# A change to a kernel

A Trainium2 kernel in Tile. Each change is traced through the code before it is run; then its result is given, and at the end why.

## The inputs

From the reference program:

~~~python
D_MODEL = 1024
BATCH = 1
SEQ = 1024
DEPTH = 1
MIX_WIDTH = D_MODEL
M_HEADS = 4
M_HEAD_DIM = (MIX_WIDTH // 2) // M_HEADS
M_WIDTH = M_HEADS * M_HEAD_DIM
CONV_WIDTH = 4
CHUNK = 64
D_HEADS = 4
D_HEAD_DIM = (MIX_WIDTH // 2) // (2 * D_HEADS)
D_WIDTH = D_HEADS * 2 * D_HEAD_DIM
Q_BLOCK = 128
P_HEADS = 8
N_KEYS = 128
N_EXPERTS = N_KEYS * N_KEYS
P_TOPK = 16
P_QUERY_DIM = 256
P_HALF = P_QUERY_DIM // 2
TOKEN_BLOCK = 128
EPS = 1e-6
NEG = -1e30
kernel_name = "hybrid_mlstm_diffattn_peer_block"
_drawn_inputs = setup_inputs
def setup_inputs(seed: int = 0) -> dict:
    key = jax.random.key(seed)
    ks = jax.random.split(key, 24)
    L, D = DEPTH, D_MODEL
    n_in = 4 * M_WIDTH + 2 * M_HEADS + 3 * D_WIDTH
    nrm = lambda k, shape, s: jax.random.normal(k, shape, jnp.float32) * s
    f_bias = jnp.linspace(3.0, 6.0, M_HEADS, dtype=jnp.float32)
    gate_b = jnp.concatenate([
        nrm(ks[7], (L, M_HEADS), 0.1),
        f_bias[None, :] + nrm(ks[8], (L, M_HEADS), 0.1)], axis=-1)
    return {
        "x": nrm(ks[0], (BATCH, SEQ, D), 1.0),
        "c": nrm(ks[1], (BATCH, D), 1.0),
        "ada_w": nrm(ks[2], (L, D, 6 * D), 0.5 * D ** -0.5),
        "ada_b": nrm(ks[3], (L, 6 * D), 0.02),
        "norm1_g": 1.0 + nrm(ks[4], (L, D), 0.02),
        "w_in": nrm(ks[5], (L, D, n_in), D ** -0.5),
        "conv_w": nrm(ks[6], (L, CONV_WIDTH, 2 * M_WIDTH), CONV_WIDTH ** -0.5),
        "conv_b": nrm(ks[9], (L, 2 * M_WIDTH), 0.02),
        "mlstm_gate_b": gate_b,
        "mlstm_norm_g": 1.0 + nrm(ks[10], (L, M_WIDTH), 0.02),
        "lambda_q1": nrm(ks[11], (L, D_HEAD_DIM), 0.1),
        "lambda_k1": nrm(ks[12], (L, D_HEAD_DIM), 0.1),
        "lambda_q2": nrm(ks[13], (L, D_HEAD_DIM), 0.1),
        "lambda_k2": nrm(ks[14], (L, D_HEAD_DIM), 0.1),
        "diff_norm_g": 1.0 + nrm(ks[15], (L, 2 * D_HEAD_DIM), 0.02),
        "w_out": nrm(ks[16], (L, MIX_WIDTH, D), MIX_WIDTH ** -0.5),
        "norm2_g": 1.0 + nrm(ks[17], (L, D), 0.02),
        "peer_w_query": nrm(ks[18], (L, D, P_HEADS * P_QUERY_DIM), D ** -0.5),
        "peer_sub_keys": nrm(ks[19], (L, P_HEADS, 2, N_KEYS, P_HALF), P_HALF ** -0.5),
        "peer_u": nrm(ks[20], (L, N_EXPERTS, D), D ** -0.5),
        "peer_v": nrm(ks[21], (L, N_EXPERTS, D), 0.1),
        "final_g": 1.0 + nrm(ks[22], (D,), 0.02),
    }
def setup_inputs(seed=0):
    import zlib
    import numpy as np
    out = dict(_drawn_inputs(seed))
    spreads = {}
    factors = {'ada_b': 3.179,
     'norm1_g': 8.0,
     'conv_b': 26.708,
     'mlstm_norm_g': 8.0,
     'lambda_q1': 3.076,
     'lambda_k1': 8.0,
     'lambda_q2': 8.0,
     'lambda_k2': 8.0,
     'diff_norm_g': 8.0,
     'norm2_g': 8.0,
     'peer_w_query': 3.554,
     'peer_sub_keys': 3.564,
     'peer_u': 3.933,
     'peer_v': 3.54,
     'final_g': 8.096}
    for name, (base, spread) in spreads.items():
        noise = np.random.default_rng([zlib.crc32(name.encode()), seed]).standard_normal(out[name].shape)
        drawn = base * np.exp(spread * noise) if base else spread * noise
        out[name] = __import__('jax').numpy.asarray(drawn.astype(out[name].dtype))
    for name, factor in factors.items():
        out[name] = (out[name] * factor).astype(out[name].dtype)
    return out
~~~

## The kernel

This version passes the check below. Parts that the changes do not touch are left out, as marked.

~~~python
import math
from contextlib import ExitStack, contextmanager
import concourse.bass as bass
import concourse.tile as tile
from concourse import mybir
from concourse._compat import with_exitstack
F32 = mybir.dt.float32
F32R = mybir.dt.float32r
F16 = mybir.dt.float16
BF16 = mybir.dt.bfloat16
I32 = mybir.dt.int32
U32 = mybir.dt.uint32
U16 = mybir.dt.uint16
AF = mybir.ActivationFunctionType
OP = mybir.AluOpType
# ... lines 16 to 18 left out
P = 128
T = 1024
D = 1024
NC = D // P
EPS = 1e-6
NEG = -1e30
HM = 4
HD = 4
PH = 8
TOPK = 16
LAM0 = 0.8 - 0.6 * math.exp(0.0)
ROWN = [TOPK // (i + 1) for i in range(TOPK)]
ROWS = [sum(ROWN[:i]) for i in range(TOPK)]
NCAND = sum(ROWN)
GROUPS = [2, 2, 2, 2]
DENSE = [2, 3, 4, 5]
GSC = 2.0 ** 14
PG, PU, PD = 100000, 200000, 300000
NBM = max(GROUPS)
# ... lines 38 to 40 left out
def kernel_body(ctx: ExitStack, tc: tile.TileContext, x, c_col, ada_w, ada_b, ada_bc, n1c,
                             w_in, conv_w, conv_b, gate_b, mngc, lq1, lk1, lq2, lk2, dngc, w_out,
                             n2c, n2r, wq, skT, pu, puT, pv, fg, out, dbg=None):
    nc = tc.nc
    pool = lambda name, bufs, **k: ctx.enter_context(tc.tile_pool(name=name, bufs=bufs, **k))
    con = pool("con", 1)
    gat = pool("gat", 1)
    psg = pool("psg", 1, space=PSUM)
    drm = pool("drm", 1, space=DRAM)
    front_ctx = ctx.enter_context(ExitStack())
    fr = front_ctx.enter_context(tc.tile_pool(name="fr", bufs=1))
    psb = front_ctx.enter_context(tc.tile_pool(name="psb", bufs=5, space=PSUM))
    pv3 = pv.rearrange("(i j) d -> i j d", j=P)
    J, JG = 4, 8
    def bank(name):
# ... lines 56 to 62 stand in the diff
    nc.vector.tensor_scalar(ident, jp, 0.0, None, op0=OP.is_equal)
    identb = con.tile([P, P], BF16, name="identb")
    nc.vector.tensor_copy(identb, ident)
    mask_lt = con.tile([P, P], BF16, name="mask_lt")
    nc.vector.tensor_scalar(mask_lt, jp, 0.0, NEG, op0=OP.is_lt, op1=OP.mult)
    mask_gt = con.tile([P, P], BF16, name="mask_gt")
    nc.vector.tensor_scalar(mask_gt, jp, 0.0, NEG, op0=OP.is_gt, op1=OP.mult)
# ... lines 70 to 77 stand in the diff
    nc.gpsimd.iota(iota16, pattern=[[1, TOPK], [0, TOPK]], base=0, channel_multiplier=0,
                   allow_small_or_imprecise_dtypes=True)
    startc = con.tile([P, TOPK, TOPK], F16, name="startc")
    rown = con.tile([P, TOPK, TOPK], F16, name="rown")
    for m in range(TOPK):
        nc.gpsimd.memset(startc[:, m], float(ROWS[m]))
        nc.gpsimd.memset(rown[:, m], float(ROWN[m - 1]) if m else 0.0)
    cc = con.tile([P, NC], F32, name="cc")
    nc.sync.dma_start(cc, c_col)
    sc = con.tile([P, NC], F32, name="sc")
    nc.scalar.activation(sc, cc, AF.Silu)
    adab = con.tile([P, 48], F32, name="adab")
    nc.sync.dma_start(adab, ada_bc)
    n1 = con.tile([P, NC], F32, name="n1")
    nc.sync.dma_start(n1, n1c)
    n2 = con.tile([P, NC], F32, name="n2")
    nc.sync.dma_start(n2, n2c)
    cw = con.tile([P, 8, 4], F32, name="cw")
    nc.sync.dma_start(cw, conv_w)
    cb_ = con.tile([P, 8], F32, name="cb_")
    nc.sync.dma_start(cb_, conv_b)
    gb = con.tile([64, 1], F32, name="gb")
# ... lines 100 to 102 left out
    mng = con.tile([P, HM + HD], F32, name="mng")
    nc.sync.dma_start(mng[:, 0:HM], mngc)
    dng = con.tile([P, 1], F32, name="dng")
    nc.sync.dma_start(dng, dngc)
    for h in range(HD):
        nc.vector.tensor_scalar(mng[:, HM + h:HM + h + 1], dng, 1.0 - LAM0, None, op0=OP.mult)
    lmb = fr.tile([P, 4, 64], F32, tag="t2", name="lmb", bufs=T2)
    for i, l in enumerate((lq1, lk1, lq2, lk2)):
        nc.sync.dma_start(lmb[:, i, :], bcast(l))
    lsum = con.tile([P, 2], F32, name="lsum")
    ljunk = fr.tile([P, 64], F32, tag="t2", name="ljunk", bufs=T2)
# ... lines 114 to 116 left out
    lexp = con.tile([P, 2], F32, name="lexp")
    nc.scalar.activation(lexp, lsum, AF.Exp)
    nlam = con.tile([P, 1], F32, name="nlam")
    nc.vector.tensor_sub(nlam, lexp[:, 1:2], lexp[:, 0:1])
    nc.vector.tensor_scalar(nlam, nlam, -LAM0, None, op0=OP.add)
# ... lines 122 to 128 stand in the diff
            if cb == 0:
                nc.vector.tensor_scalar(tmp, w, sc[:, 0:1], None, op0=OP.mult)
            else:
                nc.vector.scalar_tensor_tensor(tmp, w, sc[:, cb:cb + 1], tmp, op0=OP.mult, op1=OP.add)
            yield
        out.append(tmp)
    def mod_col(g, tmp):
        ps = gbank("ps_mod")
        for j in range(4):
            nc.tensor.matmul(ps[:, 2 * j:2 * j + 2], tmp[:, j * P:(j + 1) * P], ones[:, 0:2], start=True, stop=True)
        nc.vector.tensor_add(modc[:, g * 4:g * 4 + 4], ps[:, 0:8:2], adab[:, g * 4:g * 4 + 4])
    def mod_row(g, tmp, key, mulrow):
        ps = gbank("ps_modr")
        nc.tensor.matmul(ps[0:1], ones[:, 0:1], tmp, start=True, stop=True)
        r = fr.tile([1, 3, 512], F32, tag="t8", name="mrow", bufs=T8)
# ... lines 144 to 146 left out
        if mulrow is not None:
            nc.sync.dma_start(r[:, 2], mulrow[:, h * 512:(h + 1) * 512])
            nc.vector.scalar_tensor_tensor(r[:, 0], r[:, 0], 1.0, r[:, 2], op0=OP.add, op1=OP.mult)
        nc.sync.dma_start(rows_d[key][:, h * 512:(h + 1) * 512], r[:, 0])
    def row_tile(src, name):
        r = fr.tile([P, D], F32, tag="kv", name=name, bufs=KV)
        nc.sync.dma_start(r, bcast(src))
        return r
    B1 = modc[:, 0:8]
    A1 = con.tile([P, NC], F32, name="A1")
    B2 = modc[:, 24:32]
    A2 = con.tile([P, NC], F32, name="A2")
    def mod_first():
        for g in range(4):
            o = []
            for _ in mod_sum(g, o):
# ... lines 163 to 174 left out
    NDB = len(DENSE)
    TS = 16
    G_d = drm.tile([NDB * P // TS, P, P, TS], F32, name="G_d")
    hT_d = drm.tile([P, NC, NDB * P], F32, name="hT_d")
    x1_d = drm.tile([T, D], F32, name="x1_d")
    kd_d = drm.tile([HD, P, T], F32, name="kd_d")
    vd_d = drm.tile([T, 512], F32, name="vd_d")
    h2_d = drm.tile([T, D], F32, name="h2_d")
    Cst = fr.tile([P, HM, 129], F32, name="Cst")
    mst = con.tile([HM, 1], F32, name="mst")
    nc.vector.memset(mst, 0.0)
    hist = con.tile([P, 8, 3], F32, name="hist")
# ... lines 187 to 190 left out
    def rsqrt(r, v, t):
# ... lines 192 to 195 left out
        nc.vector.tensor_scalar(t, t, -0.5, 1.5, op0=OP.mult, op1=OP.add)
        nc.vector.tensor_mul(r, r, t)
    def rms_rstd(src, n, name):
        ms = fr.tile([P, 1], F32, tag="ms", name="ms", bufs=4)
        junk = fr.tile([P, D], BF16, tag="t2", name="junk", bufs=T2)
        nc.scalar.activation(junk[:, :n], src, AF.Square, accum_out=ms)
        nc.vector.tensor_scalar(ms, ms, 1.0 / n, EPS, op0=OP.mult, op1=OP.add)
        sq = fr.tile([P, 1], F32, tag="sq", name="sq", bufs=4)
        r = fr.tile([P, 1], F32, tag="rstd", name=name, bufs=4)
        rsqrt(r, ms, sq)
        return r
    def split(hi, lo, full):
        nc.vector.tensor_copy(hi, full)
        nc.gpsimd.tensor_tensor(lo, full, hi, op=OP.subtract)
    def to_T(rows, nb, c, scale, bias, hT, spill=None):
# ... lines 211 to 223 stand in the diff
        nc.sync.dma_start(w, src)
        ws = fr.tile([P, 2, 512], F32R, tag="ws", name="ws", bufs=WS)
        nc.scalar.activation(ws[:, 0], w, AF.Copy)
        wcnt[0] += 1
        if wcnt[0] % WSPL == 0:
# ... lines 229 to 232 left out
    def pair(ps, n):
        return ps[:, :2 * n].rearrange("p (f n) -> p f n", f=2)
    PASSES = ((0, 0), (1, 0), (0, 1))
    def proj(wsrc, col, hT, nb, mode, evac):
        n = nb * P
        m = 4 if mode == "T" else nb
        acc = [bank("ps_pj") for _ in range(2)]
        out = [acc[f // 2][:, f % 2 * n:f % 2 * n + n] for f in range(4)] if mode == "T" else acc
        for kb in range(NC):
            ws = wsplit(wsrc[kb * P:(kb + 1) * P, col:col + 512])
            next(background[0], None)
            for f in range(m):
                for i, (a, b) in enumerate(PASSES):
                    st, sp = kb == 0 and i == 0, kb == NC - 1 and i == 2
                    if mode == "T":
                        st, sp = st and f % 2 == 0, sp and f % 2 == 1
                        nc.tensor.matmul(out[f], ws[:, a, f * P:(f + 1) * P], hT[:, b, kb, :n], start=st, stop=sp)
                    else:
                        nc.tensor.matmul(out[f], hT[:, b, kb, f * P:(f + 1) * P], ws[:, a], start=st, stop=sp)
        for f in range(2):
            evac(f, acc[f])
    wg = fr.tile([P, NC, 40], F32, tag="t2", name="wg", bufs=T2)
    nc.vector.memset(wg, 0.0)
    wgs = fr.tile([P, 2, NC, 40], F32R, name="wgs")
    with nc.allow_non_contiguous_dma(reason="eight gate columns"):
        nc.sync.dma_start(wg[:, :, 0:HM], w_in[:, 2048:2052].rearrange("(kb p) j -> p kb j", p=P))
        nc.sync.dma_start(wg[:, :, 32:32 + HM], w_in[:, 2052:2056].rearrange("(kb p) j -> p kb j", p=P))
    split(wgs[:, 0], wgs[:, 1], wg)
    def mlstm_rows(hT, nb):
        n = nb * P
        ps = bank("ps_gate")
        for kb in range(NC):
            for i, (a, b) in enumerate(PASSES):
                nc.tensor.matmul(ps[0:40, :n], wgs[:, a, kb], hT[:, b, kb, :n],
                                 start=kb == 0 and i == 0, stop=kb == NC - 1 and i == 2)
        ab = fr.tile([HM, 2, NBM * P], F32, tag="gab", name="gab")
        gs = fr.tile([HM, 5, NBM * P], F32, tag="t8", name="gs", bufs=T8)
        a_, b_ = ab[:, 0, :n], ab[:, 1, :n]
        ig, z, u, e0, d = (gs[:, i, :n] for i in range(5))
        nc.scalar.activation(ig, ps[0:HM, :n], AF.Identity, bias=gb[0:HM])
        nc.scalar.activation(z, ps[32:32 + HM, :n], AF.Identity, bias=gb[32:32 + HM])
        nc.scalar.activation(u, z, AF.Abs)
        nc.scalar.activation(e0, u, AF.Exp, scale=-1.0)
        nc.scalar.activation(u, e0, AF.Identity, bias=ones[0:HM, 0:1])
        nc.vector.scalar_tensor_tensor(d, u, -1.0, e0, op0=OP.add, op1=OP.subtract)
        nc.scalar.activation(u, u, AF.Ln)
        nc.vector.scalar_tensor_tensor(z, z, 0.0, d, op0=OP.min, op1=OP.add)
        nc.vector.tensor_sub(z, z, u)
        for b in range(nb):
            s = slice(b * P, (b + 1) * P)
            nc.vector.tensor_tensor_scan(b_[:, s], sel1, z[:, s], 0.0, op0=OP.mult, op1=OP.add)
        nc.vector.tensor_sub(a_, ig, b_)
        return a_, b_
    KS = P ** -0.5
    def mlstm_chunk(first, b, a_, b_, qT, kT, v, mo, mix):
        s = slice(b * P, (b + 1) * P)
        M = fr.tile([HM, P], F32, tag="M", name="M", bufs=2)
        nc.vector.tensor_tensor_scan(M, a_[:, s], a_[:, s], mst[:, 0:1], op0=OP.max, op1=OP.max)
        R = Rst[b % 2]
        nc.vector.tensor_copy(R[0:HM], a_[:, s])
# ... lines 293 to 300 stand in the diff
        nc.vector.tensor_scalar(dg, ident[0:HM, 0:HM], dgm[:, 0:1], None, op0=OP.mult)
        nc.vector.tensor_add(mst, b_[:, b * P + P - 1:b * P + P], M[:, P - 1:P])
        ps = bank("ps_R")
        nc.tensor.transpose(ps[:, 0:P], R, ident)
        if not first:
            nc.tensor.matmul(ps[:, P:P + HM], ones[0:HM, :], dg, start=True, stop=True)
        acol = fr.tile([P, HM], F32, tag="acol", name="acol", bufs=2)
        nc.vector.tensor_copy(acol, ps[:, 0:HM])
        ex = fr.tile([P, P], F32, tag="ex", name="ex", bufs=2)
        ne = P + HM if not first else P
        nc.scalar.activation(ex[:, 0:ne - 32], ps[:, 32:ne], AF.Exp)
        inter, enm, wsc, dec = ex[:, 0:HM], ex[:, 32:32 + HM], ex[:, 64:64 + HM], ex[:, 96:96 + HM]
# ... lines 313 to 319 stand in the diff
            nc.scalar.activation(Dw[:, h * P:(h + 1) * P], pb[:, h * P:(h + 1) * P], AF.Exp, bias=acol[:, h:h + 1])
        p2 = bank("ps_sc")
        for h in range(HM):
            nc.tensor.matmul(p2[:, h * P:(h + 1) * P], kT[:, h, s], qT[:, h, s], start=True, stop=True)
        nc.vector.scalar_tensor_tensor(Dw, p2, KS, Dw, op0=OP.mult, op1=OP.mult)
        yield
        num = fr.tile([P, HM, 129], F32, tag="t2", name="num", bufs=T2)
        for hh in range(2):
# ... lines 328 to 333 left out
            else:
                p4 = bank("ps_qc")
                for j in range(2):
                    h = 2 * hh + j
                    nc.tensor.matmul(p4[:, j * 129:j * 129 + 129], qT[:, h, s], Cst[:, h, :], start=True, stop=True)
                    nc.scalar.activation(num[:, h], p4[:, j * 129:j * 129 + 129], AF.Copy, scale=inter[:, h:h + 1])
                nc.vector.tensor_add(num[:, 2 * hh:2 * hh + 2], p3[:, 0:258].rearrange("p (j e) -> p j e", j=2),
                                     num[:, 2 * hh:2 * hh + 2])
        yield
        p5 = bank("ps_kt")
        for h in range(HM):
            nc.tensor.transpose(p5[:, h * P:(h + 1) * P], kT[:, h, s], ident)
        kw = fr.tile([P, 512], F32, tag="t2", name="kw", bufs=T2)
# ... lines 347 to 349 left out
        for hh in range(2):
# ... lines 351 to 354 left out
            for j in range(2):
# ... lines 356 to 358 left out
                else:
                    nc.vector.scalar_tensor_tensor(Cst[:, h, :], Cst[:, h, :], dec[:, h:h + 1],
                                                   p6[:, j * 129:j * 129 + 129], op0=OP.mult, op1=OP.add)
        yield
# ... lines 363 to 367 left out
        hm = fr.tile([P, HM, P], F32, tag="t2", name="hm", bufs=T2)
        nc.vector.tensor_mul(hm, num[:, :, 0:128], dn[:, 1, :, None].to_broadcast([P, HM, P]))
        ms = fr.tile([P, HM], F32, tag="hms", name="hms", bufs=2)
        for h in range(HM):
            nc.vector.scalar_tensor_tensor(num[:, h, 0:128], hm[:, h], 1.0, hm[:, h], op0=OP.mult, op1=OP.mult,
                                           accum_out=ms[:, h:h + 1])
        nc.vector.tensor_scalar(ms, ms, 1.0 / P, EPS, op0=OP.mult, op1=OP.add)
# ... lines 375 to 381 stand in the diff
        pass
    def att_heads(t0, nb, dq, mix):
        ms = fr.tile([P, NBM, HD], F32, tag="ams", name="ams", bufs=1)
        units = []
        for h in range(HD):
            for b in range(nb):
                u = Unit()
                u.h, u.b, u.i, u.end = h, b, t0 + b, t0 + nb
                u.dq, u.mix, u.ms, u.first, u.units = dq, mix, ms, b == 0, units
                units.append(u)
        return units, ms
    def att_load(u):
        kT = fr.tile([P, T], F32, tag="kv", name="akT", bufs=KV)
        nc.sync.dma_start(kT[:, :u.end * P], kd_d[u.h, :, 0:u.end * P])
        vh = fr.tile([P, 8, P], F32, tag="kv", name="avh", bufs=KV)
        nc.sync.dma_start(vh[:, :u.end], vd_d[0:u.end * P, u.h * P:(u.h + 1) * P].rearrange("(s p) e -> p s e", p=P))
        for w in u.units:
            if w.h == u.h:
                w.kT, w.vh = kT, vh
    def att_S(u):
# ... lines 402 to 407 left out
        e = fr.tile([P, 2, T], F32, tag="t8", name="ae", bufs=T8)
        st = fr.tile([P, 2, 8], F32, tag="ast", name="ast", bufs=3)
        for p in range(2):
            S = []
            for j, (s0, wd) in enumerate(parts):
                ps = bank("ps_S")
                last = j == npt - 1
                nc.tensor.matmul(ps[:, :wd], u.dq[p * 64:(p + 1) * 64, h, b * P:(b + 1) * P],
# ... lines 416 to 419 left out
                S.append(ps)
# ... lines 421 to 423 left out
            for j, (s0, wd) in enumerate(parts):
                nc.scalar.activation(e[:, p, s0:s0 + wd], S[j][:, :wd], AF.Exp, scale=SCL, bias=st[:, p, 2:3],
# ... lines 426 to 430 left out
        nc.scalar.activation(e[:, 0, :w], e[:, 0, :w], AF.Copy, scale=st[:, 0, 6:7])
        nc.vector.scalar_tensor_tensor(e[:, 0, :w], e[:, 1, :w], st[:, 1, 7:8], e[:, 0, :w], op0=OP.mult, op1=OP.add)
        u.e = e
    def att_V(u):
        h, b, i, e = u.h, u.b, u.i, u.e
        po = bank("ps_o")
        for s0 in range(0, i + 1, 4):
            m = min(4, i + 1 - s0)
# ... lines 439 to 449 stand in the diff
    def att_end(nb, mix, ms):
        nc.vector.tensor_scalar(ms[:, :nb], ms[:, :nb], 1.0 / P, EPS, op0=OP.mult, op1=OP.add)
# ... lines 452 to 494 stand in the diff
                nc.vector.tensor_scalar(cv[:, :n], pre[:, f, 0:n], cw[:, g, 0:1], None, op0=OP.mult)
# ... lines 496 to 516 stand in the diff
        for k in range(len(units)):
            if k + 1 < len(units):
                att_S(units[k + 1])
            next(steps, None)
            att_V(units[k])
            if k % 2:
# ... lines 523 to 576 stand in the diff
        nc.vector.match_replace(tmp, vals[:, 0:8], src, NEG * 3e8)
        nc.vector.max(vals[:, 8:16], tmp)
        nc.vector.max_index(idx[:, 8:16], vals[:, 8:16], tmp)
    def route(sv, si, dense):
        cand = fr.tile([P, PH, NCAND], F32, tag="cand", name="cand", bufs=1)
        v4 = sv.rearrange("p (h two) k -> p h two k", two=2)
        s0, s1 = v4[:, :, 0], v4[:, :, 1]
        for i0, ni in ((0, 1), (1, 1), (2, 1), (3, 1), (4, 1), (5, 3), (8, 8)):
            w = ROWN[i0]
            dst = cand[:, :, ROWS[i0]:ROWS[i0] + ni * w].rearrange("p h (i j) -> p h i j", j=w)
            nc.vector.tensor_tensor(dst, s0[:, :, i0:i0 + ni, None].to_broadcast([P, PH, ni, w]),
                                    s1[:, :, None, 0:w].to_broadcast([P, PH, ni, w]), op=OP.add)
        fv = fr.tile([P, PH, TOPK], F32, tag="fv", name="fv", bufs=2)
        fp = fr.tile([P, PH, TOPK], U32, tag="fp", name="fp", bufs=2)
        c2 = fr.tile([P, NCAND], F32, tag="c2", name="c2", bufs=2)
        for h in range(PH):
            top16(fv[:, h], fp[:, h], cand[:, h], c2)
        KK = PH * TOPK
        pos = fr.tile([P, PH, TOPK], F16, tag="pos", name="pos", bufs=1)
        nc.vector.tensor_copy(pos, fp)
        sf = fr.tile([P, PH, TOPK], F16, tag="sf", name="sf", bufs=1)
        ds = fr.tile([P, 2, PH, TOPK], F16, tag="ds", name="ds", bufs=1)
        si4 = si.rearrange("p (h two) k -> p two h k", two=2)
        nc.vector.tensor_copy(sf, si4[:, 0])
        nc.vector.tensor_copy(ds, si4)
        nc.vector.tensor_tensor(ds[:, 0, :, 1:], sf[:, :, 1:], sf[:, :, :TOPK - 1], op=OP.subtract)
        tab = fr.tile([P, 2, PH, TOPK, TOPK], F16, tag="t8", name="tab", bufs=T8)
        big = fr.tile([P, 2, PH, TOPK, TOPK], F16, tag="t8", name="big", bufs=T8)
        for i in range(2):
            nc.scalar.activation(tab[:, i], ds[:, i, :, :, None].to_broadcast([P, PH, TOPK, TOPK]), AF.Copy)
        over = lambda c: c[:, None].to_broadcast([P, PH, TOPK, TOPK])
        each = lambda v: v[:, :, None, :].to_broadcast([P, PH, TOPK, TOPK])
        ge, pr = big[:, 0], big[:, 1]
        ii = fr.tile([P, 2, KK], F32, tag="ii", name="ii", bufs=2)
        iv = ii.rearrange("p two (h k) -> p two h k", h=PH)
        jj = fr.tile([P, PH, TOPK], F16, tag="jj", name="jj", bufs=1)
# ... lines 613 to 616 left out
        nc.vector.tensor_tensor(ge, each(pos), over(startc), op=OP.is_ge)
        nc.vector.tensor_tensor(pr, ge, tab[:, 0], op=OP.mult)
        total(iv[:, 0])
        nc.vector.tensor_tensor(pr, ge, over(rown), op=OP.mult)
        total(jj)
        nc.vector.tensor_sub(jj, pos, jj)
        nc.vector.tensor_tensor(pr, each(jj), over(iota16), op=OP.is_equal)
        nc.vector.tensor_tensor(pr, pr, tab[:, 1], op=OP.mult)
        total(iv[:, 1])
        g = (fr if dense else gat).tile([P, PH, TOPK], F32, tag="g", name="g", bufs=2 if dense else 4)
        nc.vector.tensor_tensor(g, fv, fv[:, :, 0:1].to_broadcast([P, PH, TOPK]), op=OP.subtract)
        nc.scalar.activation(g, g, AF.Exp)
        zz = fr.tile([P, PH], F32, tag="zz", name="zz", bufs=2)
        nc.vector.tensor_reduce(zz, g, axis=AX, op=OP.add)
        nc.vector.reciprocal(zz, zz)
        nc.vector.tensor_tensor(g, g, zz[:, :, None].to_broadcast([P, PH, TOPK]), op=OP.mult)
        return ii, g
    SR, SL = 4, 160
# ... lines 635 to 641 stand in the diff
        ei = gat.tile([P, P], I32, tag="ei", name="ei", bufs=4)
        nc.vector.tensor_copy(ei, ef)
        ps = gbank("ps_ei")
        nc.tensor.transpose(ps[:, :P], ef, ident)
        eT = gat.tile([P, P], I32, tag="eT", name="eT", bufs=4)
        nc.vector.tensor_copy(eT, ps[:, :P])
        return ei, eT
    class Block:
        pass
    def g_start(tb, ei, eT, g):
        o = Block()
        o.tb, o.ei, o.eT, o.g = tb, ei, eT, g
        return o
    def g_u(o, k):
        if k == 0:
            o.h2 = gat.tile([P, D], F32, tag="grow", name="h2r", bufs=2)
            nc.sync.dma_start(o.h2, h2_d[o.tb * P:(o.tb + 1) * P, :])
            o.z = gat.tile([P, P], F32, tag="z", name="z", bufs=2)
        u = gat.tile([P, D], F32, tag="gx", name="gu", bufs=GB)
        nc.gpsimd.indirect_dma_start(out=u, out_offset=None, in_=pu,
                                     in_offset=bass.IndirectOffsetOnAxis(ap=o.ei[:, k:k + 1], axis=0))
        nc.vector.scalar_tensor_tensor(u, u, 1.0, o.h2, op0=OP.mult, op1=OP.mult, accum_out=o.z[:, k:k + 1])
    def g_w(o):
        w = gat.tile([P, P], F32, tag="w", name="w", bufs=2)
        nc.scalar.activation(w, o.z, AF.Gelu)
        nc.vector.tensor_mul(w, w, o.g.rearrange("p h k -> p (h k)"))
        o.acc = psg.tile([P, D], F32, tag="ga", name="ga")
        nc.tensor.transpose(o.acc[:, :P], w, ident)
        o.wT = gat.tile([P, 4, 32], F32, tag="wT", name="wT", bufs=2)
        nc.scalar.activation(o.wT, o.acc[:, :P].rearrange("p (q r) -> p q r", q=4), AF.Copy)
    def g_v(o, m):
        r, q = divmod(m, 4)
        t = q * 32 + r
        vt = gat.tile([P, D], F32, tag="gx", name="gv", bufs=GB)
        nc.gpsimd.indirect_dma_start(out=vt, out_offset=None, in_=pv,
                                     in_offset=bass.IndirectOffsetOnAxis(ap=o.eT[:, t:t + 1], axis=0))
        st = strips[(r // SR) % 2]
        i = r % SR
        if i == 0 and q == 0:
            nc.vector.tensor_copy(st[:, :, 31:31 + 32 * SR:32], o.wT[:, :, r:r + SR])
# ... lines 682 to 684 left out
    def finish(tb, accs):
        tr = slice(tb * P, (tb + 1) * P)
# ... lines 687 to 690 left out
        for hf in range(2):
            sl = slice(hf * 512, hf * 512 + 512)
# ... lines 693 to 695 left out
        ms = gat.tile([P, 1], F32, tag="gms", name="gms", bufs=2)
# ... lines 697 to 717 left out
    def gates(ii, g, db):
        KK = PH * TOPK
        gs = fr.tile([P, 2, KK], F32, tag="gs", name="gs", bufs=1)
        gh = fr.tile([P, KK], F16, tag="gh", name="gh", bufs=1)
        gf = g.rearrange("p h k -> p (h k)")
        nc.vector.tensor_scalar(gh, gf, GSC, None, op0=OP.mult)
        nc.vector.tensor_copy(gs[:, 0], gh)
        nc.vector.scalar_tensor_tensor(gs[:, 1], gf, GSC, gs[:, 0], op0=OP.mult, op1=OP.subtract)
        ps = gbank("ps_gt")
        for i, src in enumerate((ii[:, 0], ii[:, 1], gs[:, 0], gs[:, 1])):
            nc.tensor.transpose(ps[:, i * P:(i + 1) * P], src, ident)
        dT = fr.tile([P, 4, P], F16, tag="dT", name="dT", bufs=2)
        nc.scalar.activation(dT, ps.rearrange("p (i t) -> p i t", i=4), AF.Copy)
        for tg in range(P // TS):
            stg = fr.tile([P, P, TS], F32, tag="stg", name="stg", bufs=1)
            for q in range(TS // 4):
                oh = fr.tile([P, 4, P, 4], F16, tag="oh", name="oh", bufs=1)
                t0 = tg * TS + q * 4
                cols = lambda i: dT[:, i:i + 2, None, t0:t0 + 4].to_broadcast([P, 2, P, 4])
                nc.vector.tensor_tensor(oh[:, 0:2], iotah[:, None].to_broadcast([P, 2, P, 4]), cols(0), op=OP.is_equal)
                nc.vector.tensor_tensor(oh[:, 2:4], oh[:, 1:2].to_broadcast([P, 2, P, 4]), cols(2), op=OP.mult)
                pg = gbank("ps_g")
                for r in range(4):
                    for i in (2, 3):
                        nc.tensor.matmul(pg[:, r * P:(r + 1) * P], oh[:, 0, :, r], oh[:, i, :, r], start=i == 2, stop=i == 3)
                nc.scalar.activation(stg[:, :, q * 4:q * 4 + 4].rearrange("p j t -> p t j"),
                                     pg.rearrange("p (t j) -> p t j", t=4), AF.Copy)
            nc.sync.dma_start(G_d[db * (P // TS) + tg], stg)
    def dense(dn, psd):
        n = NDB * P
        hT = dn.tile([P, 2, NC, n], F32R, name="dhT")
# ... lines 749 to 780 left out
        def v_step(g, dh, jj):
# ... lines 782 to 785 left out
            nc.scalar.activation(vs[:, 0], v, AF.Copy)
            nc.vector.tensor_sub(vs[:, 1], v, vs[:, 0])
            w = W[j]
            for tb in range(NDB):
                if jj == 0:
                    pacc[tb] = psd.tile([P, 512], F32, tag="dA", name="ps_dA", bufs=4)
                for i, (a, b) in enumerate(PASSES):
# ... lines 793 to 807 left out
                    v_step(g, m // J, m % J)
        for b, tb in enumerate(DENSE):
            finish(tb, [acc[:, b, 0:512], acc[:, b, 512:1024]])
    @contextmanager
    def later(offset):
# ... lines 813 to 833 stand in the diff
        with later(PD):
            dense(dn, psd)
_OUTS = [((1, 1024, 1024), 'float32')]
def _layouts(i):
    import numpy as np
    col = lambda a, n: np.ascontiguousarray(np.asarray(a).reshape(n, 128).T)
    g = lambda k: np.asarray(i[k])
    return [
# ... lines 842 to 847 left out
        ("w_in", g("w_in")[0]),
# ... lines 849 to 867 left out
def kernel(**inputs):
# ... lines 869 to 875 left out
    for name, a in _layouts(inputs):
        a = _np.ascontiguousarray(a)
        arrays[f"in_{name}_dram"] = a
        args.append(nc.dram_tensor(f"in_{name}_dram", a.shape, _mybir.dt.from_np(a.dtype), kind="ExternalInput").ap())
    outs = []
    for i, (shape, dtype) in enumerate(_OUTS):
        dt = _mybir.dt.from_np(_np.dtype(dtype))
        outs.append(nc.dram_tensor(f"out_{i}_dram", shape, dt, kind="ExternalOutput").ap())
# ... lines 884 to 887 left out
~~~

## The check

Each version is built for the chip and then run in the instruction-level simulator with its race detector on. The run must end, and the outputs must be finite and agree with the reference within bounds. A version can fail by a data race, a semaphore race, a deadlock, NaN or inf, wrong values, a read of memory that it has not written, or a refusal by the build. The simulator fills memory that was never written with NaN and refuses most reads of bytes that still belong to an earlier tile. Tile gives a tile its slot at its first write; tiles of one tag take their slots in the order in which the code first writes them, while other ready work may be reordered; a deadlock over slots is found when the kernel is built. The race detector takes semaphore waits and drains, with what follows from them, as order. Queue order serves between TensorE's matmuls and transposes, except in the row-tile case below; on another engine it does not order a compute instruction's write after an earlier compute instruction's read, whatever the distance. It also counts as data races, when nothing orders them, two engines on one PSUM bank and 32-partition quadrant, reads included; two matmuls from different row tiles of one tiling mode into one bank and quadrant; and two Pool instructions in which different Q7 cores both read or both write the same 16 partitions, the cores being counted from each operand's start partition. A wait on an engine's compute instruction covers its earlier compute instructions. Most reads of SBUF or PSUM bytes last written under another tensor's name are refused, padding included.

## Change 1, to the kernel above

~~~diff
--- before.py
+++ after.py
@@ -56,7 +56,7 @@
         return psb.tile([P, 512], F32, tag="b", name=name)
     def gbank(name):
         return psb.tile([P, 512], F32, tag="pg", name=name, bufs=1)
-    WS, WB, T2, C8, KV, T8, WSPL = 3, 7, 6, 4, 3, 2, 4
+    WS, WB, T2, C8, KV, T8, WSPL, RB = 3, 5, 7, 4, 2, 2, 4, 3
     jp = con.tile([P, P], I32, name="jp")
     nc.gpsimd.iota(jp, pattern=[[1, P]], base=0, channel_multiplier=-1)
     ident = con.tile([P, P], F32, name="ident")
@@ -70,8 +70,8 @@
     ones = con.tile([P, P], F32, name="ones")
     nc.vector.memset(ones, 1.0)
     sel1 = ones[0:HM, :]
-    sel4 = fr.tile([HM, HM, P], F32, name="sel4")
-    nc.vector.tensor_copy(sel4, ident[0:HM, 0:HM, None].to_broadcast([HM, HM, P]))
+    nid4 = con.tile([HM, HM], F32, name="nid4")
+    nc.vector.tensor_scalar(nid4, ident[0:HM, 0:HM], -1.0, None, op0=OP.mult)
     iotah = con.tile([P, P, 4], F16, name="iotah")
     nc.gpsimd.iota(iotah, pattern=[[1, P], [0, 4]], base=0, channel_multiplier=0, allow_small_or_imprecise_dtypes=True)
     iota16 = con.tile([P, TOPK, TOPK], F16, name="iota16")
@@ -122,7 +122,7 @@
     modc = con.tile([P, 48], F32, name="modc")
     rows_d = {k: drm.tile([1, D], F32, name=f"row_{k}") for k in ("g1", "g2", "a2", "b2")}
     def mod_sum(g, out):
-        tmp = fr.tile([P, 512], F32, tag="aT", name="mtmp", bufs=2)
+        tmp = fr.tile([P, 512], F32, tag="t2", name="mtmp", bufs=T2)
         for cb in range(NC):
             w = fr.tile([P, 512], F32, tag="wr", name="wmod", bufs=WB)
             nc.sync.dma_start(w, ada_w[cb * P:(cb + 1) * P, g * 512:(g + 1) * 512])
@@ -211,13 +211,14 @@
         ps = bank("ps_tr")
         n = nb * P
         for b in range(nb):
-            nc.tensor.transpose(ps[:, b * P:(b + 1) * P], rows[:, b, c * P:(c + 1) * P], ident)
+            nc.tensor.transpose(ps[:, b * P:(b + 1) * P], rows[b][:, c * P:(c + 1) * P], ident)
         full = fr.tile([P, NBM * P], F32, tag="t2", name="full", bufs=T2)
         nc.scalar.activation(full[:, :n], ps[:, :n], AF.Identity, scale=scale, bias=bias)
         nc.scalar.activation(hT[:, 0, c, :n], ps[:, :n], AF.Identity, scale=scale, bias=bias)
         nc.vector.tensor_sub(hT[:, 1, c, :n], full[:, :n], hT[:, 0, c, :n])
         if spill is not None:
-            nc.sync.dma_start(hT_d[:, c, spill:spill + n], full[:, :n])
+            to, lo, w = spill
+            nc.sync.dma_start(hT_d[:, c, to:to + w], full[:, lo:lo + w])
     wcnt = [0]
     def wsplit(src):
         w = fr.tile([P, 512], F32, tag="wr", name="wr", bufs=WB)
@@ -293,8 +294,9 @@
         nc.vector.tensor_scalar(R[32:32 + HM], M, mst[:, 0:1], -1.0, op0=OP.subtract, op1=OP.mult)
         nc.vector.scalar_tensor_tensor(R[64:64 + HM], M, -1.0, b_[:, s], op0=OP.mult, op1=OP.subtract)
         nc.vector.tensor_scalar(R[96:96 + HM], a_[:, s], M[:, P - 1:P], None, op0=OP.subtract)
-        nM = fr.tile([HM, P], F32, tag="nM", name="nM", bufs=2)
-        nc.vector.tensor_scalar(nM, M, -1.0, None, op0=OP.mult)
+        nM = fr.tile([HM, HM, P], F32, tag="t2", name="nM", bufs=T2)
+        nc.vector.tensor_tensor(nM, M[:, None, :].to_broadcast([HM, HM, P]),
+                                nid4[:, :, None].to_broadcast([HM, HM, P]), op=OP.mult)
         dgm = fr.tile([HM, HM], F32, tag="dgm", name="dgm", bufs=2)
         nc.vector.scalar_tensor_tensor(dgm[:, 0:1], M[:, P - 1:P], -1.0, mst, op0=OP.mult, op1=OP.add)
         dg = fr.tile([HM, HM], F32, tag="dg", name="dg", bufs=2)
@@ -313,7 +315,7 @@
         yield
         pb = bank("ps_bc")
         for h in range(HM):
-            nc.tensor.matmul(pb[:, h * P:(h + 1) * P], sel4[:, h, :], nM, start=True, stop=False)
+            nc.tensor.matmul(pb[:, h * P:(h + 1) * P], ones[0:HM, :], nM[:, h], start=True, stop=False)
             nc.tensor.matmul(pb[:, h * P:(h + 1) * P], identb, mask_lt, start=False, stop=True)
         Dw = fr.tile([P, 512], F32, tag="t2", name="Dw", bufs=T2)
         for h in range(HM):
@@ -375,7 +377,7 @@
         nc.scalar.activation(ms, ms, AF.Sqrt)
         nc.vector.reciprocal(ms, ms)
         for h in range(HM):
-            nc.vector.scalar_tensor_tensor(mix[:, b, h * P:(h + 1) * P], hm[:, h], ms[:, h:h + 1],
+            nc.vector.scalar_tensor_tensor(mix[b][:, h * P:(h + 1) * P], hm[:, h], ms[:, h:h + 1],
                                            mo[:, b, h * P:(h + 1) * P], op0=OP.mult, op1=OP.mult)
     SCL = 64 ** -0.5
     class Unit:
@@ -439,11 +441,11 @@
             pt = bank("ps_at")
             for j in range(m):
                 nc.tensor.transpose(pt[:, j * P:(j + 1) * P], e[:, 0, (s0 + j) * P:(s0 + j + 1) * P], ident)
-            aT = fr.tile([P, 512], F32, tag="aT", name="aT", bufs=2)
+            aT = fr.tile([P, 512], F32, tag="t2", name="aT", bufs=T2)
             nc.scalar.activation(aT[:, :m * P], pt[:, :m * P], AF.Copy)
             for j in range(m):
                 nc.tensor.matmul(po[:, :P], aT[:, j * P:(j + 1) * P], u.vh[:, s0 + j], start=s0 + j == 0, stop=s0 + j == i)
-        mv = u.mix[:, b, 512 + h * P:512 + (h + 1) * P]
+        mv = u.mix[b][:, 512 + h * P:512 + (h + 1) * P]
         nc.scalar.activation(mv, po[:, :P], AF.Copy)
         junk = fr.tile([P, P], F32, tag="ajunk", name="ajunk", bufs=1)
         nc.vector.scalar_tensor_tensor(junk, mv, 1.0, mv, op0=OP.mult, op1=OP.mult, accum_out=u.ms[:, b, h:h + 1])
@@ -452,43 +454,51 @@
         nc.scalar.activation(ms[:, :nb], ms[:, :nb], AF.Sqrt)
         nc.vector.reciprocal(ms[:, :nb], ms[:, :nb])
         for b in range(nb):
-            m = mix[:, b, 512:1024].rearrange("p (h e) -> p h e", h=HD)
+            m = mix[b][:, 512:1024].rearrange("p (h e) -> p h e", h=HD)
             nc.vector.tensor_tensor(m, m, ms[:, b, :, None].to_broadcast([P, HD, P]), op=OP.mult)
     W8 = NBM * P
-    def front(t0, nb):
-        n = nb * P
-        rows = fr.tile([P, NBM, D], F32, tag="rows", name="xn")
-        for b in range(nb):
-            nc.sync.dma_start(rows[:, b], x[(t0 + b) * P:(t0 + b + 1) * P, :])
-            r = rms_rstd(rows[:, b], D, "r1")
-            nc.vector.tensor_scalar(rows[:, b], rows[:, b], r, None, op0=OP.mult)
-        if t0 == 0:
+    class Group:
+        pass
+    def group(t0, nb):
+        o = Group()
+        o.t0, o.nb, o.n = t0, nb, nb * P
+        o.tr = [slice((t0 + b) * P, (t0 + b + 1) * P) for b in range(nb)]
+        return o
+    def front_in(o):
+        xn = [fr.tile([P, D], F32, tag="rows", name="xn", bufs=RB) for _ in range(o.nb)]
+        for b in range(o.nb):
+            nc.sync.dma_start(xn[b], x[o.tr[b], :])
+            r = rms_rstd(xn[b], D, "r1")
+            nc.vector.tensor_scalar(xn[b], xn[b], r, None, op0=OP.mult)
+        if o.t0 == 0:
             mod_first()
-        hT = fr.tile([P, 2, NC, W8], F32R, tag="hT", name="hT")
+        o.hT = fr.tile([P, 2, NC, W8], F32R, tag="hT", name="hT")
         for c in range(NC):
-            to_T(rows, nb, c, A1[:, c:c + 1], B1[:, c:c + 1], hT)
-        if t0 == 0:
+            to_T(xn, o.nb, c, A1[:, c:c + 1], B1[:, c:c + 1], o.hT)
+        if o.t0 == 0:
             background[0] = mod_rest()
-        dq = fr.tile([P, HD, W8], F32, tag="c8", name="dq", bufs=C8)
-        proj(w_in, 2056, hT, nb, "T", lambda f, ps: nc.scalar.activation(
-            dq[:, 2 * f:2 * f + 2, :n], pair(ps, n), AF.Copy))
+        n, t0 = o.n, o.t0
+        o.dq = fr.tile([P, HD, W8], F32, tag="c8", name="dq", bufs=C8)
+        proj(w_in, 2056, o.hT, o.nb, "T", lambda f, ps: nc.scalar.activation(
+            o.dq[:, 2 * f:2 * f + 2, :n], pair(ps, n), AF.Copy))
         kst = fr.tile([P, HD, W8], F32, tag="c8", name="kst", bufs=C8)
-        proj(w_in, 2568, hT, nb, "T", lambda f, ps: nc.scalar.activation(
+        proj(w_in, 2568, o.hT, o.nb, "T", lambda f, ps: nc.scalar.activation(
             kst[:, 2 * f:2 * f + 2, :n], pair(ps, n), AF.Copy))
         nc.sync.dma_start(kd_d[:, :, t0 * P:t0 * P + n].rearrange("h p t -> p h t"), kst[:, :, :n])
+    def front_proj(o):
+        n, nb, t0 = o.n, o.nb, o.t0
         vst = fr.tile([P, NBM, 512], F32, tag="c8", name="vst", bufs=C8)
-        proj(w_in, 3080, hT, nb, "R", lambda f, ps: nc.scalar.activation(vst[:, f], ps, AF.Copy))
+        proj(w_in, 3080, o.hT, nb, "R", lambda f, ps: nc.scalar.activation(vst[:, f], ps, AF.Copy))
         nc.sync.dma_start(vd_d[t0 * P:t0 * P + n, :].rearrange("(b p) e -> p b e", p=P), vst[:, :nb])
-        a_, b_ = mlstm_rows(hT, nb)
-        qk = []
+        o.a_, o.b_ = mlstm_rows(o.hT, nb)
+        o.qk = []
         for which in range(2):
             pre = fr.tile([P, 4, 3 + W8], F32, tag="c4", name="pre", bufs=2)
             nc.vector.tensor_copy(pre[:, :, 0:3], hist[:, which * 4:which * 4 + 4])
-            proj(w_in, which * 512, hT, nb, "T",
-                 lambda f, ps: nc.scalar.activation(
-                     pre[:, 2 * f:2 * f + 2, 3:3 + n], pair(ps, n), AF.Copy))
+            proj(w_in, which * 512, o.hT, nb, "T", lambda f, ps: nc.scalar.activation(
+                pre[:, 2 * f:2 * f + 2, 3:3 + n], pair(ps, n), AF.Copy))
             nc.vector.tensor_copy(hist[:, which * 4:which * 4 + 4], pre[:, :, n:n + 3])
-            o = fr.tile([P, HM, W8], F32, tag="c8", name="qk", bufs=C8)
+            q = fr.tile([P, HM, W8], F32, tag="c8", name="qk", bufs=C8)
             for f in range(4):
                 g = which * 4 + f
                 cv = fr.tile([P, W8], F32, tag="t2", name="cv", bufs=T2)
@@ -496,21 +506,23 @@
                 for i in range(1, 4):
                     nc.vector.scalar_tensor_tensor(cv[:, :n], pre[:, f, i:i + n], cw[:, g, i:i + 1], cv[:, :n],
                                                    op0=OP.mult, op1=OP.add)
-                nc.scalar.activation(o[:, f, :n], cv[:, :n], AF.Silu, bias=cb_[:, g:g + 1])
-            qk.append(o)
-        v = fr.tile([P, NBM, HM, 129], F32, tag="c4", name="v", bufs=2)
-        nc.vector.memset(v[:, :, :, 128:129], 1.0)
-        proj(w_in, 1024, hT, nb, "R", lambda f, ps: nc.scalar.activation(
-            v[:, f, :, 0:128], ps.rearrange("p (h e) -> p h e", h=HM), AF.Copy))
-        mo = fr.tile([P, NBM, 512], F32, tag="c8", name="mo", bufs=C8)
-        proj(w_in, 1536, hT, nb, "R", lambda f, ps: nc.scalar.activation(mo[:, f], ps, AF.Sigmoid))
+                nc.scalar.activation(q[:, f, :n], cv[:, :n], AF.Silu, bias=cb_[:, g:g + 1])
+            o.qk.append(q)
+        o.v = fr.tile([P, NBM, HM, 129], F32, tag="c4", name="v", bufs=2)
+        nc.vector.memset(o.v[:, :, :, 128:129], 1.0)
+        proj(w_in, 1024, o.hT, nb, "R", lambda f, ps: nc.scalar.activation(
+            o.v[:, f, :, 0:128], ps.rearrange("p (h e) -> p h e", h=HM), AF.Copy))
+        o.mo = fr.tile([P, NBM, 512], F32, tag="c8", name="mo", bufs=C8)
+        proj(w_in, 1536, o.hT, nb, "R", lambda f, ps: nc.scalar.activation(o.mo[:, f], ps, AF.Sigmoid))
         for _ in background[0]:
             pass
-        mix = fr.tile([P, NBM, D], F32, tag="rows", name="mix")
-        units, ams = att_heads(t0, nb, dq, mix)
+    def front_mix(o):
+        nb = o.nb
+        o.mix = [fr.tile([P, D], F32, tag="rows", name="mix", bufs=RB) for _ in range(nb)]
+        units, ams = att_heads(o.t0, nb, o.dq, o.mix)
         def rec():
             for b in range(nb):
-                yield from mlstm_chunk(t0 + b == 0, b, a_, b_, qk[0], qk[1], v, mo, mix)
+                yield from mlstm_chunk(o.t0 + b == 0, b, o.a_, o.b_, o.qk[0], o.qk[1], o.v, o.mo, o.mix)
                 yield
         steps = rec()
         att_S(units[0])
@@ -523,54 +535,66 @@
                 next(steps, None)
         for _ in steps:
             pass
-        att_end(nb, mix, ams)
-        mT = fr.tile([P, 2, NC, W8], F32R, tag="hT", name="mT")
+        att_end(nb, o.mix, ams)
+    def front_out(o):
+        nb = o.nb
+        mT = fr.tile([P, 2, NC, W8], F32R, tag="mT", name="mT")
         for c in range(NC):
-            to_T(mix, nb, c, mng[:, c:c + 1], 0.0, mT)
-        x1 = fr.tile([P, NBM, D], F32, tag="rows", name="x1")
+            to_T(o.mix, nb, c, mng[:, c:c + 1], 0.0, mT)
+        x1 = [fr.tile([P, D], F32, tag="rows", name="x1", bufs=RB) for _ in range(nb)]
+        o.x1 = x1
         for b in range(nb):
-            nc.sync.dma_start(x1[:, b], x[(t0 + b) * P:(t0 + b + 1) * P, :])
+            nc.sync.dma_start(x1[b], x[o.tr[b], :])
         g1 = row_tile(rows_d["g1"], "g1r")
         def y_evac(half):
             def f_(f, ps):
                 y = fr.tile([P, 512], F32, tag="t2", name="y", bufs=T2)
                 sl = slice(half * 512, half * 512 + 512)
                 nc.vector.tensor_mul(y, ps, g1[:, sl])
-                nc.gpsimd.tensor_tensor(x1[:, f, sl], x1[:, f, sl], y, op=OP.add)
+                nc.gpsimd.tensor_tensor(x1[f][:, sl], x1[f][:, sl], y, op=OP.add)
             return f_
         for half in range(2):
             proj(w_out, half * 512, mT, nb, "R", y_evac(half))
-        a2 = row_tile(rows_d["a2"], "a2r")
-        b2 = row_tile(rows_d["b2"], "b2r")
-        for b in range(nb):
-            tr = slice((t0 + b) * P, (t0 + b + 1) * P)
-            nc.sync.dma_start(x1_d[tr, :], x1[:, b])
-            r = rms_rstd(x1[:, b], D, "r2")
-            nc.vector.scalar_tensor_tensor(x1[:, b], x1[:, b], r, a2, op0=OP.mult, op1=OP.mult)
-            nc.vector.tensor_add(x1[:, b], x1[:, b], b2)
-            nc.sync.dma_start(h2_d[tr, :], x1[:, b])
-        h2T = fr.tile([P, 2, NC, W8], F32R, tag="hT", name="h2T")
+    def front_norm2(o):
+        x1 = o.x1
+        for b in range(o.nb):
+            nc.sync.dma_start(x1_d[o.tr[b], :], x1[b])
+            r = rms_rstd(x1[b], D, "r2")
+            nc.scalar.activation(x1[b], x1[b], AF.Copy, scale=r)
+        o.h2T = fr.tile([P, 2, NC, W8], F32R, tag="mT", name="h2T")
+        ds = [b for b in range(o.nb) if o.t0 + b in DENSE]
+        spill = (DENSE.index(o.t0 + ds[0]) * P, ds[0] * P, len(ds) * P) if ds else None
         for c in range(NC):
-            to_T(x1, nb, c, 1.0, 0.0, h2T, DENSE.index(t0) * P if t0 in DENSE else None)
+            to_T(x1, o.nb, c, A2[:, c:c + 1], B2[:, c:c + 1], o.h2T, spill)
+        rows = [b for b in range(o.nb) if o.t0 + b not in DENSE]
+        if rows:
+            a2 = row_tile(rows_d["a2"], "a2r")
+            b2 = row_tile(rows_d["b2"], "b2r")
+            for b in rows:
+                nc.vector.tensor_mul(x1[b], x1[b], a2)
+                nc.vector.tensor_add(x1[b], x1[b], b2)
+                nc.sync.dma_start(h2_d[o.tr[b], :], x1[b])
+    def front_keys(o):
+        n, nb = o.n, o.nb
         sv = [fr.tile([P, 16, TOPK], F32, tag="sv", name="sv", bufs=NBM) for _ in range(nb)]
         si = [fr.tile([P, 16, TOPK], U16, tag="si", name="si", bufs=NBM) for _ in range(nb)]
         for g in range(4):
             sk = fr.tile([P, 4, P], F32, tag="t2", name="sk", bufs=T2)
             nc.sync.dma_start(sk, skT[:, g * 4:g * 4 + 4, :])
-            q = fr.tile([P, 4, W8], F32, tag="c8", name="qp", bufs=C8)
-            proj(wq, g * 512, h2T, nb, "T", lambda f, ps: nc.scalar.activation(
-                q[:, 2 * f:2 * f + 2, :n], pair(ps, n), AF.Copy))
+            q = [fr.tile([P, 2, W8], F32, tag="t2", name="qp", bufs=T2) for _ in range(2)]
+            proj(wq, g * 512, o.h2T, nb, "T", lambda f, ps: nc.scalar.activation(q[f][:, :, :n], pair(ps, n), AF.Copy))
             for b in range(nb):
                 ps = bank("ps_s")
                 for f in range(4):
-                    nc.tensor.matmul(ps[:, f * P:(f + 1) * P], q[:, f, b * P:(b + 1) * P], sk[:, f], start=True, stop=True)
+                    nc.tensor.matmul(ps[:, f * P:(f + 1) * P], q[f // 2][:, f % 2, b * P:(b + 1) * P], sk[:, f],
+                                     start=True, stop=True)
                 s = fr.tile([P, 4, P], F32, tag="t2", name="s", bufs=T2)
                 nc.scalar.activation(s, ps.rearrange("p (f n) -> p f n", f=4), AF.Copy)
                 s2 = fr.tile([P, P], F32, tag="s2", name="s2", bufs=2)
                 for f in range(4):
                     hp = g * 4 + f
                     top16(sv[b][:, hp], si[b][:, hp], s[:, f], s2)
-        return [route(sv[b], si[b], t0 + b in DENSE) for b in range(nb)]
+        return [route(sv[b], si[b], o.t0 + b in DENSE) for b in range(nb)]
     def top16(vals, idx, src, tmp):
         nc.vector.max(vals[:, 0:8], src)
         nc.vector.max_index(idx[:, 0:8], vals[:, 0:8], src)
@@ -635,7 +659,7 @@
     strips = [gat.tile([P, 4, SL], F32, name=f"strip{q}") for q in range(2)]
     for q in range(2):
         nc.gpsimd.memset(strips[q], 0.0)
-    GB = 4
+    GB = 3
     def indices(ii, tb):
         ef = fr.tile([P, P], F32, tag="ef", name="ef", bufs=1)
         nc.vector.scalar_tensor_tensor(ef, ii[:, 0], 128.0, ii[:, 1], op0=OP.mult, op1=OP.add)
@@ -813,21 +837,28 @@
         tc.cur_priority += offset
         yield
         tc.cur_priority -= offset
-    t0 = 0
-    for nb in GROUPS:
-        rt = front(t0, nb)
+    starts = [sum(GROUPS[:i]) for i in range(len(GROUPS))]
+    gs = [group(t0, nb) for t0, nb in zip(starts, GROUPS)]
+    front_in(gs[0])
+    for k, o in enumerate(gs):
+        front_proj(o)
+        front_mix(o)
+        front_out(o)
+        if k + 1 < len(gs):
+            front_in(gs[k + 1])
+        front_norm2(o)
+        rt = front_keys(o)
         blocks = []
         for b, (ii, g) in enumerate(rt):
-            if t0 + b in DENSE:
+            if o.t0 + b in DENSE:
                 with later(PG):
-                    gates(ii, g, DENSE.index(t0 + b))
+                    gates(ii, g, DENSE.index(o.t0 + b))
             else:
-                ei, eT = indices(ii, t0 + b)
-                blocks.append(g_start(t0 + b, ei, eT, g))
+                ei, eT = indices(ii, o.t0 + b)
+                blocks.append(g_start(o.t0 + b, ei, eT, g))
         if blocks:
             with later(PU):
                 gather_stream(blocks)
-        t0 += nb
     front_ctx.close()
     with tc.tile_pool(name="dn", bufs=1, reuse_waits="tile") as dn, \
             tc.tile_pool(name="psd", bufs=1, space=PSUM, reuse_waits="tile") as psd:
~~~

### Trace

1. The hunks, in order.
   - Constants: `WB` 7→5, `T2` 6→7, new `RB` = 3.
   - `sel4` ([4,4,128], pool `fr`) becomes `nid4` ([4,4], pool `con`).
   - `mtmp` moves from tag `aT` to `t2`.
   - `to_T` indexes `rows[b]`, and `spill` becomes a tuple of three.
   - `nM` becomes [4,4,128] in tag `t2`, and the `pb` matmul takes `ones[0:HM]` with `nM[:, h]`.
   - `mix` becomes a list, and `aT` moves to `t2`.
   - `front` is split into `front_in`, `front_proj`, `front_mix`, `front_out`, `front_norm2` and `front_keys`. `rows` tiles shrink from [P,2,D] to [P,D] with `bufs=RB`. `mT` and `h2T` get tag `mT`.
   - The norm-2 affine goes through `A2`/`B2`. `qp` is two `t2` tiles. `GB` goes 4→3.
   - The driver calls `front_in(gs[k + 1])` between `front_out(o)` and `front_norm2(o)`.

2. Does the new `nM` product give the same values? The write is `nM = M[:, None, :] * nid4[:, :, None]`, so nM[k,h,t] = -M[k,t] where k = h, else 0. The matmul with `ones[0:HM, :]` sums over four partitions and gives -M[h,t] on all 128 output partitions. The old form, `sel4[:, h]` against -M, gave the same. Both SBUF inputs start at partition 0, and M is finite, so 0·M stays 0. `nid4` is written from `ident` before any use. Values hold.

3. `to_T` spill. Group 0 (blocks 0,1) has ds = [] and spill None. Group 1 (2,3) gives (0, 0, 256). Group 2 (4,5) gives (2·128, 0, 256). Group 3 gives None. `hT_d` has 4·128 columns, so the spills cover 0..511 exactly once.

4. Norm-2 algebra. `x1[b]` is scaled by r, then the transposed tile gets scale `A2[:, c]` and bias `B2[:, c]`. Non-dense rows get `a2` and `b2` afterwards, before the DMA to `h2_d`. Dense blocks no longer write `h2_d`, and `g_u`, its printed reader, is used on non-dense blocks. The writer of `A2` and of `modc` columns 24..31 is in left-out lines; `front_proj` exhausts `background[0]` before `front_norm2` in any case.

5. Tag `t2` with seven slots. In a chunk `nM`, `Dw`, `num`, `kw` and `hm` are the long-lived tiles, at most five together, with one `aT` beside them. In `front_keys`, `sk`, two `qp`, `s` and possibly the next `sk` make five. A background `mtmp` holds one slot over its eight steps while `cv` tiles rotate through the others. The largest `t2` tile is `num`, 516·4 = 2064 bytes; two-half `qp` tiles are 2·256·4 = 2048 bytes and fit. No shortage appears.

6. Tag `c8`, four slots: dq, kst, vst, q, k, mo. When mo is written, dq, q and k are live, so four fit. The next group's dq and kst come after `front_mix` has finished with all of them. Tag `hT` has one slot: the next group's `hT` is first written after this group's last `proj` from it, `w_in, 1536`. Tag `mT` has one slot: `h2T` follows the `w_out` projections. These three close on their readers.

7. Tag `rows`, three slots of 4096 bytes, group 0.
   - `front_in(gs[0])`: xn0→s0, xn1→s1; released after the eight `to_T`.
   - `front_mix`: mix0 and mix1 take two slots, for example s2 and s0.
   - `front_out`: x1_0 takes s1. x1_1 waits for a `mix` tile, released by the `to_T(o.mix, ...)` transposes, which need only tag `mT` and banks. It then takes s2. Once the other mix tile is released, s0 is free.
   
   So far every wait points backwards in the code.

8. Next call: `front_in(gs[1])`, before `front_norm2(gs[0])`. xn0' takes s0. xn1' is first written by `nc.sync.dma_start(xn[b], x[o.tr[b], :])` with b = 1, and needs a fourth slot. x1_0 and x1_1 of group 0 hold s1 and s2. Their remaining accessors are all in `front_norm2`: the DMA to `x1_d`, `rms_rstd(x1[b], D, "r2")`, the scaling, the transposes, and for group 0 the `a2` multiply, the `b2` add and the `h2_d` stores. The question: can that later code run before xn1' gets its slot, since ready work may be reordered?

9. `rms_rstd` for x1_0 first writes `ms` (tag `ms`, 4 slots), `junk` (tag `t2`), `sq` and `rstd`. In code order the `ms` sequence is ms(xn0'), ms(xn1'), ms(x1_0). ms(xn1') is first written by the `Square` activation that reads xn1'. First writes of one tag keep code order, so ms(x1_0) cannot take its slot before ms(xn1'). The number of free `ms` slots does not matter. The cycle is: xn1' waits for the release of x1_0 or x1_1; that release waits for `rms_rstd(x1[b])`; that waits, through the order of tag `ms`, for the `Square` on xn1'; and that waits for xn1'.

10. The same knot closes through `junk` in `t2`, where the eight `full` tiles of group 1's `to_T` come first too, and through bank tag `b`, where the `ps_tr` transposes read both xn tiles. Could either x1 tile be released without those? Both feed `rms_rstd` and `to_T` in `front_norm2`, so neither can. Four `rows` slots would be held together (x1_0, x1_1, xn0', xn1') against `RB` = 3. It is met at k = 0 whatever the schedule. The old order used one [P,2,D] slot serially: x1's last reader came before the next group's xn, so nothing pointed forward.

11. Space. Net growth in bytes per partition: wr -4096, t2 +2064, sel4 -2048, nid4 about +16, aT -4096, rows 12288-8192 = +4096, nM -1024, mT +16384, gx -4096; sum +7200. The printed tiles come near the 208 KiB usable, but left-out lines of `finish` and elsewhere hold further tiles, so the total cannot be formed. A refusal for space stays possible, not shown.

12. `GB` = 3: each `g_u` or `g_v` writes one `gx` tile and consumes it; three slots only lessen overlap. `nc.gpsimd.tensor_tensor(x1[f][:, sl], ...)` has SBUF operands only, as required, since by the Trainium skill's "PSUM — Partial Sum Buffer" GpSimd cannot touch PSUM. Here `y` is SBUF.

13. Weighing. The arithmetic and indices hold. The certain fault is the slot cycle of steps 8 and 9, first met when group 1's second `xn` is placed while group 0's two `x1` tiles are alive. The build's scheduling should report a deadlock before any simulation. Lack of SBUF space is the second, weaker candidate.

Verdict before the run: it deadlocks (chance of passing: 4 in 100).

### Result

The version deadlocked.

~~~text
DeadlockException: Deadlock detected!
Tile v_7131 (needed by I-7132, InstMemset from kernel.py::512) is waiting for a slot of tag 'c4' of pool 'fr' (bufs=2); all of that tag's slots are held by pre_6795, pre_6963.
Tile xn_2314 (needed by I-2329, InstDMACopy from kernel.py::470) is waiting for a slot of tag 'rows' of pool 'fr' (bufs=3); all of that tag's slots are held by x1_2115, x1_2116, xn_2313.
Tile ws_2456 (needed by I-2457, InstActivation from kernel.py::227) is waiting for a slot of tag 'ws' (without tag= or offset=, a tile's tag is its name) of pool 'fr' (bufs=3); all of that tag's slots are held by ws_2405, ws_2422, ws_2439.
Tile wr_2544 (needed by I-2545, InstDMACopy from kernel.py::225) is waiting for a slot of tag 'wr' (without tag= or offset=, a tile's tag is its name) of pool 'fr' (bufs=5); all of that tag's slots are held by wr_2454, wr_2471, wr_2488, wr_2505, wr_2522.
Tile ps_tr_2379 (needed by I-2380, InstMatmult from kernel.py::214) is waiting for a slot of tag 'b' of pool 'psb' (bufs=5); all of that tag's slots are held by ps_tr_2344, ps_tr_2351, ps_tr_2358, ps_tr_2365, ps_tr_2372.
If the tiles on a line above must be live at the same time, raise bufs= for their tag or give some of them another tag.
  line 915, in kernel: with _tile.TileContext(nc, schedule_with_timeline_sim=True) as tc:
~~~

## Trying a fix

Steps 8 and 9 found it: xn_2314 lacks a 'rows' slot because x1_2115, x1_2116 and xn_2313 hold all three, and the x1 readers stand behind `front_in(gs[k + 1])`. Calling it after `front_norm2(o)` supplies the release; a fourth slot would cost 4096 tight bytes.

~~~diff
--- before.py
+++ after.py
@@ -845,7 +845,7 @@
         front_mix(o)
         front_out(o)
+        front_norm2(o)
         if k + 1 < len(gs):
             front_in(gs[k + 1])
-        front_norm2(o)
         rt = front_keys(o)
         blocks = []
~~~

Both x1 tiles now have every reader ahead of the next xn pair, so three slots suffice, while the next group's input still precedes the key projections. No space is added, but the printed tiles nearly fill SBUF and a refusal may have been hidden. `KV` also falls to 2; the next avh can wait for `att_V`, which needs no later kv tile. Left-out gather code with `GB` = 3 remains a smaller risk. Chance of passing: 77 in 100.

The patched version passed the check.

The run confirms that the moved call removes the deadlock and that the tiles fit; the patched version was not run on a chip. The patch cures the fault for the check. It gives up the place of the next group's input ahead of `front_norm2`, keeping it ahead of `front_keys`. `RB` could be raised instead, but the "tight bytes" of that choice rest partly on left-out lines.

## Why change 1 failed

The rule is Tile's: first writes within one tag keep code order, so a tile that finds every slot held needs a release that no later first write of a blocked tag has to precede. Before the change, one [P, 2, D] slot of tag `rows` sufficed, because the last reader of `x1` stood in the code before the next group's `xn`.

On a chip. The build stops while the instructions are being ordered, so no program exists and nothing reaches a chip.

The trace in hindsight. Steps 8 and 9 decided it, and the holders named in the message agree with step 8. The `ms` order of step 9 and the `t2` order of step 10 are not shown by the message; the five `ps_tr` tiles fit the bank order of step 10. Which of these tags blocks first is not named.

False: step 11, "sum +7200". `KV` goes 3→2, one [P, D] F32 slot or -4096 bytes, which step 1's constants also omit; the listed items then give +3104. Also false: step 7, "which need only tag `mT` and banks". `to_T` also writes `full` in tag `t2`; those tiles are released within `to_T`, so the outcome of step 7 stands.

The space doubt of steps 11 and 13 rested on left-out lines. The patched version allocates the same tiles as the failing one and was built, so that second candidate was no fault. Step 4 left the writer of `A2` to unprinted lines, and the passing check found no fault there.

To carry over. When a change starts the next group's tiles before the current group's last readers of the same tag, count the tiles of that tag live at once against `bufs`. Then check whether the releasing code needs other tags whose earlier first writes belong to the blocked group.
